# A change to a kernel

A Trainium2 kernel in Tile for eight cores. Each change is traced through the code before it is run; then its result is given, and at the end why.

## The inputs

From the reference program:

~~~python
D_MODEL = 1024
BATCH = 1
SEQ = 256
DEPTH = 2
HEAD_DIM = 64
A_Q_HEADS = 8
A_KV_HEADS = 2
B_GROUPS = ((128, 1), (512, 4), (2048, 16))
B_HEADS = 4
N_B = len(B_GROUPS)
D_FF = 4 * D_MODEL
GRID_W = 64
ROPE_THETA = 10000.0
Q_BLOCK = 128
EPS = 1e-6
A_Q_W = A_Q_HEADS * HEAD_DIM
A_KV_W = A_KV_HEADS * HEAD_DIM
B_W = B_HEADS * HEAD_DIM
IN_SIZES = [A_Q_W, A_KV_W, A_KV_W] + [B_W] * (3 * N_B) + [D_MODEL, D_MODEL]
IN_W = sum(IN_SIZES)
IN_SPLITS = [int(v) for v in np.cumsum(IN_SIZES)[:-1]]
kernel_name = "hybrid_gqa_axial_dilated_gated_encoder"
_drawn_inputs = setup_float32
def setup_float32(seed: int = 0) -> dict:
    key = jax.random.key(0)
    ks = jax.random.split(key, 16)
    f = jnp.float32
    nrm = lambda k, shape, fan: jax.random.normal(k, shape, f) * (fan ** -0.5)
    return {
        "x": jax.random.normal(ks[0], (BATCH, SEQ, D_MODEL), f),
        "c": jax.random.normal(ks[1], (BATCH, D_MODEL), f),
        "w_ada": nrm(ks[2], (DEPTH, D_MODEL, 6 * D_MODEL), D_MODEL),
        "b_ada": 0.02 * jax.random.normal(ks[3], (DEPTH, 6 * D_MODEL), f),
        "g_mix": 1.0 + 0.05 * jax.random.normal(ks[4], (DEPTH, D_MODEL), f),
        "g_mlp": 1.0 + 0.05 * jax.random.normal(ks[5], (DEPTH, D_MODEL), f),
        "w_in": nrm(ks[6], (DEPTH, D_MODEL, IN_W), D_MODEL),
        "q_norm_a": 1.0 + 0.05 * jax.random.normal(ks[7], (DEPTH, HEAD_DIM), f),
        "k_norm_a": 1.0 + 0.05 * jax.random.normal(ks[8], (DEPTH, HEAD_DIM), f),
        "q_norm_b": 1.0 + 0.05 * jax.random.normal(ks[9], (DEPTH, N_B, HEAD_DIM), f),
        "k_norm_b": 1.0 + 0.05 * jax.random.normal(ks[10], (DEPTH, N_B, HEAD_DIM), f),
        "w_branch_a": nrm(ks[11], (DEPTH, A_Q_W, D_MODEL), A_Q_W),
        "w_branch_b": nrm(ks[12], (DEPTH, B_W, D_MODEL), B_W),
        "w_out": nrm(ks[13], (DEPTH, D_MODEL, D_MODEL), D_MODEL),
        "w_ff1": nrm(ks[14], (DEPTH, D_MODEL, D_FF), D_MODEL),
        "w_ff2": nrm(ks[15], (DEPTH, D_FF, D_MODEL), D_FF),
    }
def setup_float32(seed=0):
    import zlib
    import numpy as np
    out = dict(_drawn_inputs(seed))
    spreads = {}
    factors = {'g_mix': 4.752, 'q_norm_a': 8.0, 'k_norm_a': 8.0, 'q_norm_b': 8.0, 'k_norm_b': 8.0}
    for name, (base, spread) in spreads.items():
        noise = np.random.default_rng([zlib.crc32(name.encode()), seed]).standard_normal(out[name].shape)
        drawn = base * np.exp(spread * noise) if base else spread * noise
        out[name] = __import__('jax').numpy.asarray(drawn.astype(out[name].dtype))
    for name, factor in factors.items():
        out[name] = (out[name] * factor).astype(out[name].dtype)
    return out
def setup_inputs():
    return {k: jnp.asarray(v).astype(jnp.bfloat16) for k, v in setup_float32(0).items()}
~~~

## The kernel

This version passes the check below. Parts that the changes do not touch are left out, as marked.

~~~python
import numpy as np
import ml_dtypes
import concourse.bass as bass
import concourse.tile as tile
from concourse import mybir
GROUPS = [list(range(8))]
AF = mybir.ActivationFunctionType
OP = mybir.AluOpType
AX = mybir.AxisListType
ET = mybir.EngineType
BF = mybir.dt.bfloat16
F16 = mybir.dt.float16
# ... lines 13 to 22 left out
def _const_table():
    pos = np.arange(256)
    def cs(p, dim):
# ... lines 26 to 29 left out
    cc, cs_ = cs(pos % 64, 32)
    bc, bs = cs(pos, 64)
# ... lines 32 to 56 left out
def _body(tc, nc, ins, out, const_d, mask_d, sb, ps):
    sp, act, dve, pe, pool_e = nc.sync, nc.scalar, nc.vector, nc.tensor, nc.gpsimd
    spid = sp.partition_id()
    gpid = pool_e.partition_id()
    def S(name, shape, dt=F32, tag=None):
        return sb.tile(shape, dt, name=name, tag=tag or name)
    def P1(name, shape, dt=F32):
        return ps.tile(shape, dt, name=name, tag="s", bufs=6)
    def P2(name, shape, dt=F32):
        return ps.tile(shape, dt, name=name, tag="d", bufs=1)
    def load(eng, after=None, **kw):
        d = eng.dma_start(**kw)
        if after is not None:
            tc.add_manual_dep(d.ins, after.ins.name, mybir.DependencyInfo(mybir.DependencyClass.Sync, mybir.DependencyReason.DATA), reason="paced load")
        return d
    ones = S("ones", [128, 512], BF)
# ... lines 73 to 75 left out
    def warm(n):
        wt = P1("warm", [128, 512])
        for _ in range(n):
            pe.matmul(wt[:], ones[:, 0:128], ones[:], start=True, stop=True)
# ... lines 80 to 82 left out
    cT = S("cT", [128, 1], BF)
    act.dma_start(out=cT[:], in_=ins["c"].rearrange("a b -> b a"))
    xr = S("xr", [128, 2, 1024], BF, "mg")
    act.dma_start(out=xr[:, 0, :], in_=ins["x"][0, 0:128, :])
    act.preload_act_table_set("natural_log_exp_and_others")
# ... lines 88 to 98 stand in the diff
    pool_e.dma_start(out=gh[:, :, 1:4, :], in_=one(ins["k_norm_b"][:, :, :]))
# ... lines 100 to 108 stand in the diff
    kv64 = (spid // 4) * 64
    p64 = spid * 64
# ... lines 111 to 127 left out
    w_in = [None, None]
    regroups = []
    def load_win(l, pieces, after=None):
        src = ins["w_in"][l].rearrange("(k p) f -> p k f", p=128)
        for nm in pieces:
            o, s, n = WIN[nm]
            if nm in ("ka", "qa"):
                stg = S(f"stg{nm}", [128, 8, 64], BF)
                load(sp, after, out=stg[:], in_=src[:, :, bass.ds(s, n)])
                mk = lambda e, o=o, n=n, stg=stg: e.tensor_copy(
                    w_in[l][:, :, o:o + n].rearrange("p k (h b d) -> p k h b d", h=2, b=2),
                    stg[:].rearrange("p k (b h d) -> p k h b d", h=2, b=2))
                regroups.append(mk)
            else:
                load(sp, after, out=w_in[l][:, :, o:o + n], in_=src[:, :, bass.ds(s, n)])
            after = None
    QK = ["ka", "qa", "kb0", "kb1", "kb2", "qb1", "qb2", "qb0"]
    V = ["va", "vb0", "vb1", "vb2"]
    G = ["ga", "gb"]
    w_in[0] = S("w_in0", [128, 8, 1024], BF, "w_in")
    load_win(0, QK[:2])
    mask = S("mask", [128, 768], BF)
    xo = S("xo", [128, 2, 128], BF)
    def load_ada(t, l, lo, n, after=None):
        for i in range(0, n, 8):
            load(sp, after, out=t[:, 128 * i:128 * i + 1024], in_=ins["w_ada"][l, :, 128 * (lo + i):128 * (lo + i) + 1024])
            after = None
    wadaB = S("wadaB", [128, 4096], BF)
    wbA, wbB, wo, f1, f2 = [], [], [], [], []
# ... lines 157 to 164 left out
        sp.dma_start(out=o[:], in_=ins["w_out"][l].rearrange("(k p) f -> p k f", p=128)[:, :, c128])
# ... lines 166 to 172 left out
    def load_f1(l, lo, hi, after=None):
        f1src = ins["w_ff1"][l].rearrange("(k p) f -> p k f", p=128)
        for i in range(lo, hi):
            load(sp, after, out=f1[l][:, 2 * i:2 * i + 2, :], in_=f1src[:, 2 * i:2 * i + 2, :])
            after = None
    def load_f2(l, lo, hi, after=None):
        f2src = ins["w_ff2"][l].rearrange("(k p) f -> p k f", p=128)
        for i in range(lo, hi):
            load(sp, after, out=f2[l][:, i, :], in_=f2src[:, i, :])
            after = None
    alloc_mlp(0)
    def load_rest0(after):
        load_win(0, QK[3:5], after=after)
        sp.dma_start(out=ropet[:], in_=const_d[:, 0:512])
        load_win(0, QK[5:])
        sp.dma_start(out=mask[:], in_=mask_d[bass.ds((spid % 2) * 128, 128), :])
        load_win(0, V + G)
        load_ada(wadaB, 0, 16, 32)
        load_ada(wadaA, 1, 0, 16)
        load_proj(0)
        sp.dma_start(out=xo[:], in_=ins["x"][0].rearrange("(t p) f -> p t f", p=128)[:, :, bass.ds(spid * 128, 128)])
        load_f1(0, 0, 2)
    ones32 = S("ones32", [128, 128])
    pool_e.memset(ones32[:], 1.0)
    id16 = S("id16", [128, 128], F16)
# ... lines 198 to 208 stand in the diff
    act.activation(sg[:, 1:2], sg[:, 0:1], AF.Exp, scale=-1.0)
    act.activation(sg[:, 2:3], sg[:, 1:2], AF.Ln, bias=1.0)
    act.activation(sg[:, 3:4], sg[:, 2:3], AF.Exp, scale=-1.0)
    ca = S("ca", [128, 1])
    dve.tensor_mul(ca[:], cT[:], sg[:, 3:4])
# ... lines 214 to 220 stand in the diff
        part = S(f"adas_{name}", [128, n])
# ... lines 222 to 228 stand in the diff
        m = dve.tensor_reduce(r[:], g[:].rearrange("p r j -> p j r"), AX.X, OP.add)
# ... lines 230 to 236 stand in the diff
    rst = S("rst", [128, 2])
    def rstd(t):
        act.activation(rst[:, t:t + 1], ss[:, t:t + 1], AF.Ln, scale=1.0 / 1024, bias=eps[:])
        act.activation(rst[:, t:t + 1], rst[:, t:t + 1], AF.Exp, scale=-0.5)
    act.activation(junk[:], xr[:, 0, :], AF.Square, accum_out=ss[:, 0:1])
    rstd(0)
# ... lines 243 to 251 stand in the diff
    act.mul(xn[:, 1, 512:1024], xr[:, 1, 512:1024], rst[:, 1:2])
    gc = S("gc", [128, 2, 8, 64])
    def gains(l):
        gp = P1(f"gainp{l}", [128, 8, 64])
        pe.matmul(gp[:], ones[0:1, 0:128], gh[:, l].rearrange("p a d -> p (a d)"), start=True, stop=True)
        for i in (0, 4):
            act.activation(gc[:, l, i, :].rearrange("p (h b d) -> p h b d", h=2, b=2),
                           gp[:, i, :].rearrange("p (b h d) -> p h b d", h=2, b=2), AF.Copy, scale=1.0 if i == 0 else 0.125)
        act.copy(gc[:, l, 1:4, :], gp[:, 1:4, :])
        act.activation(gc[:, l, 5:8, :], gp[:, 5:8, :], AF.Copy, scale=0.125)
    xT = [P1(f"xT{i}", [128, 2, 256]) for i in range(4)]
    vT = S("vT", [128, 128])
    vTp = P1("vTp", [128, 128], BF)
# ... lines 265 to 276 stand in the diff
            Gt = S(f"G{i}{l}", [128, 2, 5, 64], F32 if l == 0 else F16)
            for lo, n, tab in ((0, 1, 0), (1, 3, 2), (4, 1, 0)):
                sh = (128, 2, n, 64)
                pool_e.tensor_tensor(Gt[:, :, lo:lo + n, :], gc[:, l, lo:lo + n, :].unsqueeze(1).to_broadcast(sh),
                                     rope[:, :, tab + i:tab + i + 1, :].to_broadcast(sh), OP.mult)
            O = S(f"O{i}{l}", [128, 3, 64], F32 if l == 0 else F16)
            pool_e.tensor_tensor(O[:], gc[:, l, 5:8, :],
# ... lines 284 to 287 left out
    ada_reduce("A", gA, 16, ada[0][:, 0:16], vT[:, 0:16])
    s0 = S("s0", [128, 8])
    dve.scalar_tensor_tensor(s0[:], ada[0][:, 8:16], 1.0, vT[:, 96:104], OP.add, OP.mult)
    for mk in regroups:
# ... lines 292 to 301 stand in the diff
    gains(1)
    tabs = [rope_tables(0), None]
    half = bass.ds((ppid % 2) * 128, 128)
    state = {}
    def own_scale(name, l, col, gcol):
        s = S(name, [128, 1])
        dve.scalar_tensor_tensor(s[:], ada[l][:, bass.ds(vpid + col, 1)], 1.0, vT[:, bass.ds(vpid + gcol, 1)], OP.add, OP.mult)
        return s
    def ada_rest(l, xres):
        s2 = own_scale(f"s2_{l}", l, 32, 112 + 8 * l)
        sh2 = S(f"sh2_{l}", [128, 8], F16)
        dve.tensor_copy(sh2[:], ada[l][:, 24:32])
        own = S(f"own_{l}", [128, 3])
        dve.tensor_copy(own[:, 0:1], ada[l][:, bass.ds(vpid + 16, 1)])
        dve.tensor_scalar(own[:, 1:2], ada[l][:, bass.ds(vpid + 40, 1)], 64.0, None, OP.mult)
        dve.tensor_mul(own[:, 2:3], own[:, 0:1], s2[:])
        xrs = S(f"xrs{l}", [128, 2, 128])
        dve.tensor_scalar(xrs[:], xres[:], s2[:], None, OP.mult)
# ... lines 320 to 350 stand in the diff
        yield gb
# ... lines 352 to 364 stand in the diff
        vs = S(f"vs{name}", [128, 2])
# ... lines 366 to 373 stand in the diff
    def as_row(name, sd):
        rp = P1(f"rp{name}", [1, 256])
        for t in range(2):
            pe.transpose(rp[:, 128 * t:128 * t + 128], sd[:, t:t + 1], id32)
# ... lines 378 to 392 stand in the diff
        lastk = l == 0
        w = w_in[l]
        rows = [slice(0, 128), slice(128, 256)]
        if l == 0:
            passes = (hhi, hlo)
            hid = lambda a, k, t: a[:, k, rows[t]]
            hid_all = lambda k: hhi[:, k, :].rearrange("p (t f) -> p t f", t=2)
            hid_own = lambda a, k: a[:, k, bass.ds((ppid % 2) * 128, 128)]
        else:
            passes = (xg,)
            hid = lambda a, k, t: a[:, t, k, :]
# ... lines 404 to 410 stand in the diff
                m = pe.matmul(p[:], rows_of(hf, k), w[:, k, lo:hi], start=(k == 0 and i == 0),
                              stop=(lastk and k == 7 and i == len(passes) - 1))
            return m
        half_t = [lambda a, k, t=t: hid(a, k, t) for t in range(2)]
        epsb = [eps[:], eps[:], eps[:]]
        row = None
        if l == 0:
            for k in range(8):
                proj(qk[0], half_t[0], 0, 320, k)
                if k < 4:
                    proj(qk[1], half_t[1], 0, 320, k)
            for k in range(4, 8):
                proj(qk[1], half_t[1], 0, 320, k)
            for k in range(8):
# ... lines 425 to 444 stand in the diff
            rbg = on_columns("g", rrow, pool_e)
            next(rbg)
        G0, O0, G1, O1 = tabs[l]
        kT = S(f"kT{l}", [128, 2, 256], dt, "kT")
        qaT = S(f"qaT{l}", [64, 256], dt, "qaT")
        qbT = S(f"qbT{l}", [128, 2, 128], dt, "qbT")
        class Head:
            pass
        def nr_load(nm, p, n, eb):
            H = Head()
            H.nm, H.n, H.tg = nm, n, nm[1:]
            q = S(f"q{nm}", [128, n, 64], dt, f"q{H.tg}")
            act.copy(q[:].rearrange("p h d -> p (h d)"), p[:])
            H.pv = q[:]
            H.sq, H.ms, H.eb = S(f"sq{nm}", [128, n, 64], F32, f"sq{H.tg}"), S(f"ms{nm}", [128, n]), eb
            H.t1 = S(f"t1{nm}", [128, n, 64], dt, f"t1{H.tg}")
            H.t2 = S(f"t2{nm}", [128, n, 64], dt, f"t2{H.tg}")
            H.f = S(f"f{nm}", [128, n, 64], dt, f"f{H.tg}")
            H.fin = S(f"fin{nm}", [128, n, 64], dt, f"fin{H.tg}")
            return H
        def nr_square(H, accum):
            if accum:
                for i in range(H.n):
                    act.activation(H.sq[:, i, :], H.pv[:, i, :], AF.Square, accum_out=H.ms[:, i:i + 1])
                nr_scale(H)
            else:
                act.activation(H.sq[:], H.pv, AF.Square)
        def nr_sum(H):
            dve.tensor_reduce(H.ms[:], H.sq[:], AX.X, OP.add)
            nr_scale(H)
# ... lines 475 to 477 left out
        def nr_mul(t, H, C):
            dve.tensor_tensor(t[:], H.pv, C, OP.mult)
        def nr_add(H, eng):
            for h in range(2):
                eng.tensor_tensor(H.f[:, :, 32 * h:32 * h + 32], H.t1[:, :, 32 * h:32 * h + 32], H.t2[:, :, 32 - 32 * h:64 - 32 * h], OP.add)
        def nr_fin(H):
            dve.tensor_tensor(H.fin[:], H.f[:], H.ms[:].unsqueeze(2).to_broadcast((128, H.n, 64)), OP.mult)
# ... lines 485 to 496 stand in the diff
                dve.tensor_scalar(v16[:, t, :], vp[:, t, :], rrow[:, t:t + 1], None, OP.mult)
# ... lines 498 to 505 stand in the diff
                    m = m.rearrange("p h (s f) -> p s h f", s=2)
                pe.matmul(o, w[:, k, 768 + 128 * g:896 + 128 * g], m, start=(k == 0 and g == 0), stop=(k == 7 and g == 1))
        gt = [S(f"gt{l}{g}", [128, 2, 128], F32, f"gt{g}") for g in range(2)]
        def gate_in(g):
            if l == 0:
                dve.tensor_scalar(gt[g][:], gp[:, g], -40.0, None, OP.max)
# ... lines 512 to 518 left out
        def k_transposes(t, fin):
            tp = P1(f"tp{l}{t}", [128, 3, 128], dt)
            pe.transpose(tp[:, 0, :], fin[:, 0:128], idt)
            pe.transpose(tp[0:64, 2, :], fin[:, 256:320], idt)
            pe.transpose(tp[:, 1, :], fin[:, 128:256], idt)
            act.copy(kT[:, :, 128 * t:128 * t + 128], tp[:, 0:2, :])
            act.copy(qaT[:, 128 * t:128 * t + 128], tp[0:64, 2, :])
        mx = S(f"mx{l}", [128, 3])
# ... lines 527 to 599 stand in the diff
        for t in range(2):
            for c in range(2):
                pe.matmul(ptA[:, c, t, :], PA[:, t, 128 * c:128 * c + 128], dgs[:, t, :], start=True, stop=True)
        act.copy(PAT[:], ptA[:])
        dve.reciprocal(rs[:, 2:3], sm[:, 2:3])
        dve.tensor_scalar(dgs[:, 2, :], id16[:], rs[:, 2:3], None, OP.mult)
        values_scale(1, act)
        gate_in(0)
        ptB = [P1(f"ptB{l}{j}", [128, 3, 128]) for j in range(2)]
        for c in range(6):
            pe.matmul(ptB[c // 3][:, c % 3, :], PB[:, 128 * c:128 * c + 128], dgs[:, 2, :], start=True, stop=True)
        dve.tensor_copy(PBT[:, 0:3], ptB[0][:])
        act.copy(PBT[:, 3:6], ptB[1][:])
        opA = P1(f"opA{l}", [128, 128])
        for t in range(2):
            for c in range(2):
                pe.matmul(opA[64 * t:64 * t + 64, :], v16[:, c, 0:64], PAT[:, c, t, :], start=(c == 0), stop=(c == 1))
        osA = S(f"osA{l}", [128, 128], F16)
        osB = S(f"osB{l}", [128, 64], F16)
        dve.tensor_copy(osA[:], opA[:])
        opB = P1(f"opB{l}", [128, 64])
        for s in range(2):
            for i, g in enumerate((0, 2, 1)):
                for c in range(2):
                    n = 2 * i + c
                    pe.matmul(opB[64 * s:64 * s + 64, :], v16[:, c, 64 + 64 * g:128 + 64 * g], PBT[:, n, 64 * s:64 * s + 64], start=(n == 0), stop=(n == 5))
        m = dve.tensor_copy(osB[:], opB[:])
# ... lines 627 to 642 stand in the diff
                pe.transpose(xop[:, t, :], xo[:, t, :], idb[:])
# ... lines 644 to 650 stand in the diff
                pe.matmul(y[:, t, 0:128], wbA[l][64 * t:64 * t + 64, r, :], ogA[64 * t:64 * t + 64, r, :], start=(r == 0), stop=(r == 7))
        for hf in range(2):
            for hh in range(4):
                for s in range(2):
                    pe.matmul(y[:, s, 128 + 64 * hf:192 + 64 * hf], wbB[l][64 * s:64 * s + 64, hh, :], ogB[64 * s:64 * s + 64, 2 * hh + hf, :], start=(hh == 0), stop=(hh == 3))
        m4 = S(f"m4{l}", [128, 2, 2, 128], F32, "m4")
        mix = S(f"mix{l}", [128, 2, 128], F16)
        sf = lambda ap: ap.rearrange("p (s f) -> p s f", s=2)
        for h in range(2):
# ... lines 660 to 668 stand in the diff
        sh2, own, xrs = state[l]
        xps = [P1(f"xp{l}{t}", [128, 128]) for t in range(2)]
        x1s = S(f"x1s{l}", [128, 2, 128], F16)
        x1 = S(f"x1{l}", [128, 2, 128])
        st = Stats(f"m{l}", x1)
        for t in range(2):
            for k in range(8):
# ... lines 676 to 696 stand in the diff
            sh1 = S("sh1_1", [128, 8], F16)
            dve.tensor_copy(sh1[:], ada[1][:, 0:8])
            state["sh1"] = sh1
            own1 = S("own1", [128, 1])
            dve.tensor_mul(own1[:], own[:, 1:2], s1[:])
            x1m = S("x1m", [128, 2, 128])
            dve.tensor_scalar(x1m[:], x1[:], s1[:], None, OP.mult)
        u = S(f"u{l}", [128, 2, 4, 128], F16, "u")
        ups = [P1(f"up{l}{t}", [128, 4, 128]) for t in range(2)]
# ... lines 706 to 735 stand in the diff
                    pe.matmul(p[:, d - d0, :], f2[l][:, k, 128 * d:128 * d + 128], u[:, t, k, :], start=(k == 0 and (d == d0 or len(ks) == 4)), stop=(k == 3 and (len(ks) == 4 or d == ds_[-1])))
        p00 = P1(f"pp{l}00", [128, 4, 128])
        ff2(0, p00, 0, range(4), range(2))
        ff2(0, p00, 0, range(4), range(2, 4))
        act.copy(po[:, 0, 0:4, :], p00[:])
        p01 = P1(f"pp{l}01", [128, 2, 128])
        ff2(0, p01, 4, range(4, 6), range(4))
# ... lines 743 to 749 stand in the diff
        p11 = P1(f"pp{l}11", [128, 2, 128])
        ff2(1, p11, 4, range(4, 6), range(4))
        act.copy(po[:, 1, 4:6, :], p11[:])
# ... lines 753 to 763 stand in the diff
            x2 = S("x2", [128, 2, 128])
            st = Stats("a1", x2)
            for t in range(2):
                for r in range(8):
                    pe.matmul(sps[t][:], id16[:], pr[:, t, r, :], start=(r == 0), stop=(r == 7))
# ... lines 769 to 804 stand in the diff
    layer(1, xg1, sg1, x2)
~~~

## The check

Each version is built for the chip and then run in the instruction-level simulator with its race detector on. The run must end, and the outputs must be finite and agree with the reference within bounds. A version can fail by a data race, a semaphore race, a deadlock, NaN or inf, wrong values, a read of memory that it has not written, or a refusal by the build. The simulator fills memory that was never written with NaN and refuses most reads of bytes that still belong to an earlier tile. Tile gives a tile its slot at its first write; tiles of one tag take their slots in the order in which the code first writes them, while other ready work may be reordered; a deadlock over slots is found when the kernel is built. The race detector takes semaphore waits and drains, with what follows from them, as order. Queue order serves between TensorE's matmuls and transposes, except in the row-tile case below; on another engine it does not order a compute instruction's write after an earlier compute instruction's read, whatever the distance. It also counts as data races, when nothing orders them, two engines on one PSUM bank and 32-partition quadrant, reads included; two matmuls from different row tiles of one tiling mode into one bank and quadrant; and two Pool instructions in which different Q7 cores both read or both write the same 16 partitions, the cores being counted from each operand's start partition. A wait on an engine's compute instruction covers its earlier compute instructions. Most reads of SBUF or PSUM bytes last written under another tensor's name are refused, padding included.

## Change 1, to the kernel above

~~~diff
--- before.py
+++ after.py
@@ -88,11 +88,14 @@
     wadaA = S("wadaA", [128, 2048], BF)
     for i in range(2):
         sp.dma_start(out=wadaA[:, 1024 * i:1024 * i + 1024], in_=ins["w_ada"][0, :, 1024 * i:1024 * i + 1024])
-    sp.dma_start(out=xr[:, 1, :], in_=ins["x"][0, 128:256, :])
     id32t = S("id32", [128, 128], F32)
     sp.dma_start(out=id32t[:], in_=const_d[:, 512:640])
     id32 = id32t[:]
     vec = S("vec", [128, 128], BF)
+    sp.dma_start(out=vec[0:96, :], in_=ins["b_ada"].rearrange("l (j p) -> (l j) p", p=128))
+    sp.dma_start(out=vec[96:112, :], in_=ins["g_mix"].rearrange("l (j p) -> (l j) p", p=128))
+    sp.dma_start(out=vec[112:128, :], in_=ins["g_mlp"].rearrange("l (j p) -> (l j) p", p=128))
+    sp.dma_start(out=xr[:, 1, :], in_=ins["x"][0, 128:256, :])
     gh = S("gh", [1, 2, 8, 64], BF)
     one = lambda ap: ap.unsqueeze(0)
     pool_e.dma_start(out=gh[:, :, 0, :], in_=one(ins["k_norm_a"][:, :]))
@@ -100,9 +103,6 @@
     pool_e.dma_start(out=gh[:, :, 4, :], in_=one(ins["q_norm_a"][:, :]))
     pool_e.dma_start(out=gh[:, :, 5:7, :], in_=one(ins["q_norm_b"][:, 1:3]))
     pool_e.dma_start(out=gh[:, :, 7, :], in_=one(ins["q_norm_b"][:, 0]))
-    pool_e.dma_start(out=vec[0:96, :], in_=ins["b_ada"].rearrange("l (j p) -> (l j) p", p=128))
-    pool_e.dma_start(out=vec[96:112, :], in_=ins["g_mix"].rearrange("l (j p) -> (l j) p", p=128))
-    pool_e.dma_start(out=vec[112:128, :], in_=ins["g_mlp"].rearrange("l (j p) -> (l j) p", p=128))
     ropet = S("ropet", [128, 512], F32)
     rope = ropet[:].rearrange("p (t a d) -> p t a d", t=2, a=4)
     h64 = (spid // 2) * 64
@@ -198,11 +198,21 @@
     pool_e.tensor_copy(id16[:], id32)
     idb = S("idb", [128, 128], BF)
     pool_e.tensor_copy(idb[:], id32)
-    def exchange(*parts):
-        with tc.collective(replica_groups=GROUPS, shared_outs=[p[0] for p in parts], sems=len(parts)) as cc:
-            incs = [cc.remote_dma_broadcast_einops(dst, src, remote_sem=sem, **kw) for sem, (dst, src, kw) in zip(cc.sems, parts)]
-            for sem, inc, (dst, _, _) in zip(cc.sems, incs, parts):
-                cc.wait_inc(sem, inc, acquire=[dst])
+    class Exchange:
+        def __init__(self, outs, sends):
+            self.open = tc.collective(replica_groups=GROUPS, shared_outs=outs, sems=sends)
+            self.cc = self.open.__enter__()
+            self.sems = list(self.cc.sems)
+        def send(self, *parts):
+            got = []
+            for dst, src, kw in parts:
+                sem = self.sems.pop(0)
+                got.append((sem, self.cc.remote_dma_broadcast_einops(dst, src, remote_sem=sem, **kw), dst))
+            for sem, inc, dst in got:
+                self.cc.wait_inc(sem, inc, acquire=[dst])
+        def close(self):
+            assert not self.sems
+            self.open.__exit__(None, None, None)
     GATHER = dict(repeat="R p f -> S p R f")
     sg = S("sg", [128, 4])
     dve.tensor_scalar(sg[:, 0:1], cT[:], -40.0, None, OP.max)
@@ -214,7 +224,7 @@
     chl = S("chl", [128, 2], F16)
     dve.tensor_copy(chl[:, 0:1], ca[:])
     dve.tensor_sub(chl[:, 1:2], ca[:], chl[:, 0:1])
-    def ada_part(name, wt, n):
+    def ada_part(name, wt, n, g=None):
         p = P1(f"adap_{name}", [128, n, 2])
         for j in range(n):
             pe.matmul(p[:, j, :], wt[:, 128 * j:128 * j + 128], chl[:], start=True, stop=True)
@@ -222,7 +232,8 @@
         m = dve.tensor_reduce(part[:], p[:], AX.X, OP.add)
         if name == "A":
             load_rest0(m)
-        g = S(f"adag_{name}", [128, 8, n])
+        if g is None:
+            g = S(f"adag_{name}", [128, 8, n])
         return g, (g[:], part[:], GATHER), m
     def ada_reduce(name, g, n, dst, bias):
         r = S(f"adar_{name}", [128, n])
@@ -230,7 +241,7 @@
         dve.tensor_add(dst, r[:], bias)
         return m
     junk = S("junk", [128, 1024], BF, "wadaB")
-    junk2 = S("junk2", [128, 1024], BF, "x1g")
+    junk2 = S("junk2", [128, 512], BF, "pr")
     ss = S("ss", [128, 3])
     xnh = S("xnh", [128, 4096], F32, "x16")
     xn = xnh[:, 0:2048].rearrange("p (t f) -> p t f", t=2)
@@ -243,9 +254,11 @@
     m = dve.tensor_scalar(xn[:, 0, :], xr[:, 0, :], rst[:, 0:1], None, OP.mult)
     load_win(0, QK[2:3], after=m)
     gA, eA, _ = ada_part("A", wadaA, 16)
-    exchange(eA)
+    ex = Exchange([gA[:]], 1)
+    ex.send(eA)
+    ex.close()
     act.activation(junk[:, 0:512], xr[:, 1, 0:512], AF.Square, accum_out=ss[:, 1:2])
-    dve.scalar_tensor_tensor(junk2[:, 0:512], xr[:, 1, 512:1024], 1.0, xr[:, 1, 512:1024], OP.mult, OP.mult, accum_out=ss[:, 2:3])
+    dve.scalar_tensor_tensor(junk2[:], xr[:, 1, 512:1024], 1.0, xr[:, 1, 512:1024], OP.mult, OP.mult, accum_out=ss[:, 2:3])
     dve.tensor_add(ss[:, 1:2], ss[:, 1:2], ss[:, 2:3])
     rstd(1)
     dve.tensor_scalar(xn[:, 1, 0:512], xr[:, 1, 0:512], rst[:, 1:2], None, OP.mult)
@@ -265,12 +278,12 @@
     def x_transposes(t):
         for k in range(8):
             pe.transpose(xT[k // 2][:, k % 2, 128 * t:128 * t + 128], xn[:, t, 128 * k:128 * k + 128], id32)
-    gains(0)
     x_transposes(0)
     pe.transpose(vTp[:], vec[:], idb[:])
+    warm(3)
     x_transposes(1)
     dve.tensor_copy(vT[:], vTp[:])
-    warm(3)
+    warm(4)
     def rope_tables(l):
         tabs = []
         for i in range(2):
@@ -292,10 +305,12 @@
         mk(dve)
     regroups.clear()
     h32 = xnh[:, 2048:4096].rearrange("p (k f) -> p k f", k=8)
-    hhi = S("hhi", [128, 8, 256], F16, "x1g")
+    hhi = S("hhi", [128, 8, 256], F16, "x2g")
     hlo = S("hlo", [128, 8, 256], F16, "po")
     for k in range(8):
         m = act.activation(h32[:, k, :], xT[k // 2][:, k % 2, :], AF.Identity, scale=s0[:, k:k + 1], bias=ada[0][:, k:k + 1])
+        if k == 3:
+            gains(0)
     for lo, hi in ((0, 1), (1, 2), (2, 4), (4, 6), (6, 7), (7, 8)):
         dve.tensor_copy(hhi[:, lo:hi, :], h32[:, lo:hi, :])
         dve.tensor_sub(hlo[:, lo:hi, :], h32[:, lo:hi, :], hhi[:, lo:hi, :])
@@ -320,31 +335,34 @@
         state[l] = (sh2, own, xrs)
     def bias_mlp(l):
         sh2 = state[l][0]
-        bp = P1(f"b1p{l}", [1, 512])
-        b1 = S(f"b1_{l}", [1, 512], F16)
-        for k in range(8):
-            pe.matmul(bp[:], sh2[:, k:k + 1], f1[l][:, k, :], start=(k == 0), stop=(k == 7))
-            if k == 2:
-                yield None
-        act.copy(b1[:], bp[:])
-        yield b1
+        bp = P1(f"b1p{l}", [128, 4])
+        for j in range(4):
+            for k in range(8):
+                pe.matmul(bp[:, j:j + 1], f1[l][:, k, 128 * j:128 * j + 128], sh2[:, k:k + 1], start=(k == 0), stop=(k == 7))
+        b1 = S(f"b1_{l}", [128, 4])
+        act.activation(b1[:], bp[:], AF.Copy, scale=0.125)
+        return b1
     def bias_in():
         sh1 = state["sh1"]
         b = S("bin", [1, 768], F16)
-        for lo, hi in ((0, 512), (512, 768)):
-            bp = P1(f"binp{lo}", [1, hi - lo])
+        def column(p, c, o):
             for k in range(8):
-                pe.matmul(bp[:], sh1[:, k:k + 1], w_in[1][:, k, lo:hi], start=(k == 0), stop=(k == 7))
-                if lo == 0 and k == 4:
-                    yield
-            if lo:
-                yield
-            act.copy(b[:, lo:hi], bp[:])
+                pe.matmul(p[:, c:c + 1], w_in[1][:, k, o:o + 128], sh1[:, k:k + 1], start=(k == 0), stop=(k == 7))
+        for lo, n in ((0, 4), (512, 2)):
+            cp = P1(f"bcol{lo}", [128, n])
+            for c in range(n):
+                column(cp, c, lo + 128 * c)
+            cs = S(f"bcs{lo}", [128, n], F16)
+            act.copy(cs[:], cp[:])
+            yield
+            rp = P1(f"brow{lo}", [1, n, 128], F16)
+            for c in range(n):
+                pe.transpose(rp[:, c, :], cs[:, c:c + 1], id16[:])
+            act.copy(b[:, lo:lo + 128 * n], rp[:].rearrange("p c f -> p (c f)"))
             yield b
         gbp = P1("gbp", [128, 2])
         for g in range(2):
-            for k in range(8):
-                pe.matmul(gbp[:, g:g + 1], w_in[1][:, k, 768 + 128 * g:896 + 128 * g], sh1[:, k:k + 1], start=(k == 0), stop=(k == 7))
+            column(gbp, g, 768 + 128 * g)
         yield
         gb = S("gbias", [128, 2])
         act.copy(gb[:], gbp[:])
@@ -352,13 +370,13 @@
     class Stats:
         def __init__(self, name, x):
             self.name, self.x = name, x
-            self.sq = S(f"sqx{name}", [128, 2, 128], F32, "sqx")
+            self.sq = S(f"sqx{name}", [128, 2, 128], BF, "sqx")
         def square(self, t):
-            act.activation(self.sq[:, t, :], self.x[:, t, :], AF.Square)
+            return act.activation(self.sq[:, t, :], self.x[:, t, :], AF.Square)
         def send(self):
             vp = P1(f"vps{self.name}", [128, 2])
             for t in range(2):
-                pe.matmul(vp[:, t:t + 1], self.sq[:, t, :], ones32[:, 0:1], start=True, stop=True)
+                pe.matmul(vp[:, t:t + 1], self.sq[:, t, :], ones[:, 0:1], start=True, stop=True)
             sv = S(f"sv{self.name}", [128, 2])
             return sv, dve.tensor_copy(sv[:], vp[:])
     def recv_stats(name, g):
@@ -366,8 +384,10 @@
         dve.tensor_reduce(vs[:], g[:].rearrange("p r t -> p t r"), AX.X, OP.add)
         ln = S(f"ln{name}", [128, 2])
         act.activation(ln[:], vs[:], AF.Ln, scale=1.0 / 1024, bias=eps[:])
-        sd = S(f"sd{name}", [128, 2])
-        act.activation(sd[:], ln[:], AF.Exp, scale=0.5)
+        sd = None
+        if not name.startswith("m"):
+            sd = S(f"sd{name}", [128, 2])
+            act.activation(sd[:], ln[:], AF.Exp, scale=0.5)
         rr = S(f"rr{name}", [128, 2])
         act.activation(rr[:], ln[:], AF.Exp, scale=-0.5)
         return vs, rr, sd
@@ -378,15 +398,20 @@
         row = S(f"row{name}", [1, 256], F16)
         act.copy(row[:], rp[:])
         return row
-    def on_columns(name, col, eng):
+    def on_columns(name, col, eng, scale=1.0):
         dd = S(f"dd{name}", [128, 2, 128], F16, "dd")
         for t in range(2):
-            eng.tensor_scalar(dd[:, t, :], id16[:], col[:, t:t + 1], None, OP.mult)
+            eng.tensor_scalar(dd[:, t, :], id16[:], col[:, t:t + 1], scale, OP.mult, OP.mult)
         yield
         bp = P1(f"bc{name}", [128, 256])
         pe.matmul(bp[:], ones[:, 0:128], dd[:].rearrange("p t f -> p (t f)"), start=True, stop=True)
         yield bp
     hsf = lambda ap: ap.rearrange("p (h s f) -> p s h f", h=2, s=2)
+    def masks(l):
+        sc = P2(f"sc{l}", [128, 2, 512])
+        pe.matmul(sc[:, 0, :], idb[:], mask[:, 0:512], start=True, stop=False)
+        pe.matmul(sc[:, 1, 0:256], idb[:], mask[:, 512:768], start=True, stop=False)
+        return sc
     def layer(l, xg, sgat, xres):
         dt = F32 if l == 0 else F16
         idt = id32 if l == 0 else id16[:]
@@ -404,7 +429,7 @@
             hid_all = lambda k: xg[:, :, k, :]
             hid_own = lambda a, k: a[:, bass.ds(ppid % 2, 1), k, :].rearrange("p t f -> p (t f)")
         src = passes[0]
-        qk = [P1(f"qk{l}{t}", [128, 320]) for t in range(2)]
+        qk = [P1(f"qk{l}{t}", [128, 320]) for t in range(2)] if l == 0 else [state["qk0"], P1("qk11", [128, 320])]
         qb = P1(f"qb{l}", [128, 192])
         def proj(p, rows_of, lo, hi, k):
             for i, hf in enumerate(passes):
@@ -425,20 +450,21 @@
                 proj(qb, hid_own, 320, 512, k)
         else:
             brow = state["brow"]
-            for k in range(8):
+            for k in range(4, 8):
                 proj(qk[0], half_t[0], 0, 320, k)
-            for k in range(3):
-                proj(qk[1], half_t[1], 0, 320, k)
             vs, rrow, sd = recv_stats("a1", sgat)
+            proj(qk[1], half_t[1], 0, 320, 0)
             row = as_row("a1", sd)
             ev = S("ev", [128, 3])
             dve.tensor_scalar(ev[:, 0:2], vs[:], EPS / 1024, EPS * EPS, OP.mult, OP.add)
             dve.tensor_copy(ev[:, 2:3], ev[:, bass.ds(vpid % 2, 1)])
             epsb = [ev[:, 0:1], ev[:, 1:2], ev[:, 2:3]]
-            for k in range(3, 8):
+            for k in range(1, 5):
                 proj(qk[1], half_t[1], 0, 320, k)
-            for t in range(2):
-                pe.matmul(qk[t][:], row[:, rows[t]], brow[:, 0:320], start=False, stop=True)
+            pe.matmul(qk[0][:], row[:, rows[0]], brow[:, 0:320], start=False, stop=True)
+            for k in range(5, 8):
+                proj(qk[1], half_t[1], 0, 320, k)
+            pe.matmul(qk[1][:], row[:, rows[1]], brow[:, 0:320], start=False, stop=True)
             for k in range(8):
                 proj(qb, hid_own, 320, 512, k)
             pe.matmul(qb[:], row[:, half], brow[:, 320:512], start=False, stop=True)
@@ -485,12 +511,12 @@
             return H.fin[:].rearrange("p h d -> p (h d)")
         vp = P1(f"vp{l}", [128, 2, 256])
         v16 = S(f"v16{l}", [128, 2, 256], F16, "v16")
-        def values(t):
-            for k in range(8):
+        def values(t, lo=0, hi=8):
+            for k in range(lo, hi):
                 pe.matmul(vp[:, t, :], hid(src, k, t), w[:, k, 512:768], start=(k == 0 and t == 0), stop=(lastk and t == 1 and k == 7))
         def values_scale(t, eng):
             if l == 0:
-                dve.tensor_copy(v16[:, t, :], vp[:, t, :])
+                (act.copy if eng is act else dve.tensor_copy)(v16[:, t, :], vp[:, t, :])
             elif eng is act:
                 act.mul(v16[:, t, :], vp[:, t, :], rrow[:, t:t + 1])
             else:
@@ -498,8 +524,8 @@
         def values_bias():
             for t in range(2):
                 pe.matmul(vp[:, t, :], row[:, rows[t]], brow[:, 512:768], start=False, stop=(t == 1))
-        def gate(g):
-            for k in range(8):
+        def gate(g, lo=0, hi=8):
+            for k in range(lo, hi):
                 o, m = gp[:, g], hid_all(k)
                 if g == 1:
                     o = o.rearrange("p s (h f) -> p s h f", h=2)
@@ -527,73 +553,98 @@
         sm = S(f"sm{l}", [128, 3])
         PA = S(f"PA{l}", [128, 2, 256], F16, "PA")
         PB = S(f"PB{l}", [128, 768], F16, "PB")
-        sc = P2(f"sc{l}", [128, 2, 512])
+        sc = masks(l) if l == 0 else state["sc"]
         scB = sc[:].rearrange("p b f -> p (b f)")[:, 0:768]
-        pe.matmul(sc[:, 0, :], idb[:], mask[:, 0:512], start=True, stop=False)
-        pe.matmul(sc[:, 1, 0:256], idb[:], mask[:, 512:768], start=True, stop=False)
-        if l == 1:
-            next(state["bi"])
         values(0)
         H0 = nr_load(f"{l}0", qk[0], 5, epsb[0])
         nr_square(H0, False)
-        H1 = nr_load(f"{l}1", qk[1], 5, epsb[1])
         nr_mul(H0.t1, H0, G0[:, 0])
         nr_mul(H0.t2, H0, G1[:, 0])
+        H1 = nr_load(f"{l}1", qk[1], 5, epsb[1])
+        if l == 1:
+            nr_square(H1, False)
         nr_sum(H0)
         nr_add(H0, dve)
-        nr_square(H1, True)
+        if l == 0:
+            nr_square(H1, True)
+        Ho = nr_load(f"{l}o", qb, 3, epsb[2])
+        nr_square(Ho, False)
         nr_mul(H1.t1, H1, G0[:, 1])
+        if l == 1:
+            nr_sum(H1)
         fin0 = nr_fin(H0)
         nr_mul(H1.t2, H1, G1[:, 1])
         nr_add(H1, dve)
-        Ho = nr_load(f"{l}o", qb, 3, epsb[2])
+        if l == 1:
+            nr_mul(Ho.t1, Ho, O0[:])
+            nr_sum(Ho)
         k_transposes(0, fin0)
-        nr_square(Ho, True)
+        if l == 1:
+            values(1)
         fin1 = nr_fin(H1)
-        nr_mul(Ho.t1, Ho, O0[:])
+        if l == 0:
+            nr_sum(Ho)
+            nr_mul(Ho.t1, Ho, O0[:])
         nr_mul(Ho.t2, Ho, O1[:])
         nr_add(Ho, dve)
         fino = nr_fin(Ho)
-        values(1)
-        if l == 1:
+        k_transposes(1, fin1)
+        gp = P1(f"gp{l}", [128, 2, 2, 128])
+        if l == 0:
+            values(1)
+        else:
             next(state["bi"])
-        k_transposes(1, fin1)
+            gate(0, 0, 4)
         tpo = P1(f"tpo{l}", [128, 2, 128], dt)
         pe.transpose(tpo[:, 0, :], fino[:, 0:128], idt)
         pe.transpose(tpo[64:128, 1, :], fino[:, 128:192], idt)
         dve.tensor_copy(qbT[:, 0, :], tpo[:, 0, :])
         dve.tensor_copy(qbT[64:128, 1, :], tpo[64:128, 1, :])
         if l == 1:
+            next(state["bi"])
+        scA = P1(f"scA{l}", [128, 2, 256])
+        for t in range(2):
+            pe.matmul(scA[:, t, :], qaT[:, rows[t]], kT[0:64, 0, :], start=True, stop=True)
+        dve.tensor_reduce(mx[:, 0:2], scA[:], AX.X, OP.max, negate=True)
+        ogA = S(f"ogA{l}", [128, 8, 128], F16, "ogA")
+        ogB = S(f"ogB{l}", [128, 8, 64], F16, "ogB")
+        mg = S(f"mg{l}", [128, 2, 8, 128], F16, "mg")
+        x1g = S(f"x1g{l}", [128, 2, 8, 128], F16, "x1g")
+        sgm = S(f"sgm{l}", [128, 8, 2])
+        gB = S(f"adag_B{l}", [128, 8, 32])
+        outs_ = [ogA[:], ogB[:], gB[:]]
+        if l == 0:
+            gC = S("adag_C", [128, 8, 16])
+            outs_.append(gC[:])
+        ex = Exchange(outs_ + [mg[:, 0], mg[:, 1], x1g[:, 0], x1g[:, 1], sgm[:]], 9 if l == 0 else 8)
+        pe.matmul(sc[:, 0, 256:512], qbT[64:128, 0, :], kT[64:128, 1, :], start=False, stop=False)
+        pe.matmul(sc[:, 1, 0:256], qbT[0:64, 0, :], kT[0:64, 1, :], start=False, stop=True)
+        pe.matmul(sc[:, 0, 0:256], qbT[64:128, 1, :], kT[64:128, 0, :], start=False, stop=True)
+        if l == 1:
+            values_bias()
+            gate(0, 4, 8)
+            gate(1)
             rbp = next(rbg)
             next(state["bi"])
+        for t in range(2):
+            act.activation(PA[:, t, :], scA[:, t, :], AF.Exp, bias=mx[:, t:t + 1], accum_out=sm[:, t:t + 1])
+        dve.tensor_reduce(mx[:, 2:3], scB, AX.X, OP.max, negate=True)
+        act.activation(PB[:], scB, AF.Exp, bias=mx[:, 2:3], accum_out=sm[:, 2:3])
+        if l == 0:
+            gate(0)
+        else:
             rb = S("rb", [128, 2, 2, 128])
             act.copy(rb[:, :, 0, :], rbp[:].rearrange("p (s f) -> p s f", s=2))
             act.copy(rb[:, :, 1, :].rearrange("p s (h f) -> p s h f", h=2), hsf(rbp[:]))
             state["gbias"] = next(state["bi"])
-        else:
-            warm(1)
-        scA = P1(f"scA{l}", [128, 2, 256])
-        for t in range(2):
-            pe.matmul(scA[:, t, :], qaT[:, rows[t]], kT[0:64, 0, :], start=True, stop=True)
-        dve.tensor_reduce(mx[:, 0:2], scA[:], AX.X, OP.max, negate=True)
-        pe.matmul(sc[:, 0, 256:512], qbT[64:128, 0, :], kT[64:128, 1, :], start=False, stop=False)
-        pe.matmul(sc[:, 1, 0:256], qbT[0:64, 0, :], kT[0:64, 1, :], start=False, stop=True)
-        pe.matmul(sc[:, 0, 0:256], qbT[64:128, 1, :], kT[64:128, 0, :], start=False, stop=True)
-        for t in range(2):
-            act.activation(PA[:, t, :], scA[:, t, :], AF.Exp, bias=mx[:, t:t + 1], accum_out=sm[:, t:t + 1])
-        dve.tensor_reduce(mx[:, 2:3], scB, AX.X, OP.max, negate=True)
-        act.activation(PB[:], scB, AF.Exp, bias=mx[:, 2:3], accum_out=sm[:, 2:3])
-        if l == 1:
-            values_bias()
-        gp = P1(f"gp{l}", [128, 2, 2, 128])
-        gate(0)
-        gate(1)
         rs = S(f"rs{l}", [128, 3])
         dgs = S(f"dgs{l}", [128, 3, 128], F16, "dgs")
         dve.reciprocal(rs[:, 0:2], sm[:, 0:2])
         for t in range(2):
             dve.tensor_scalar(dgs[:, t, :], id16[:], rs[:, t:t + 1], None, OP.mult)
         values_scale(0, dve)
+        if l == 0:
+            gate(1)
         PAT = S(f"PAT{l}", [128, 2, 2, 128], F16, "PAT")
         PBT = S(f"PBT{l}", [128, 6, 128], F16, "PBT")
         ptA = P1(f"ptA{l}", [128, 2, 2, 128])
@@ -627,16 +678,13 @@
         if l == 0:
             load_f1(l, 2, 4, after=m)
         else:
-            load_f2(l, 0, 4, after=m)
-        ogA = S(f"ogA{l}", [128, 8, 128], F16, "ogA")
-        ogB = S(f"ogB{l}", [128, 8, 64], F16, "ogB")
+            load_f2(l, 0, 2, after=m)
         gate_in(1)
         gate_out()
-        gB, eB, m = ada_part(f"B{l}", wadaB, 32)
-        if l == 0:
-            load_f2(l, 0, 2, after=m)
-            gC, eC, _ = ada_part("C", wadaA, 16)
-            exchange((ogA[:], osA[:], GATHER), (ogB[:], osB[:], GATHER), eB, eC)
+        gB, eB, m = ada_part(f"B{l}", wadaB, 32, gB)
+        if l == 0:
+            gC, eC, _ = ada_part("C", wadaA, 16, gC)
+            ex.send((ogA[:], osA[:], GATHER), (ogB[:], osB[:], GATHER), eB, eC)
             tabs[1] = rope_tables(1)
             xop = P1("xop", [128, 2, 128], BF)
             for t in range(2):
@@ -644,7 +692,7 @@
             xres = S("xres0", [128, 2, 128])
             dve.tensor_copy(xres[:], xop[:])
         else:
-            exchange((ogA[:], osA[:], GATHER), (ogB[:], osB[:], GATHER), eB)
+            ex.send((ogA[:], osA[:], GATHER), (ogB[:], osB[:], GATHER), eB)
         y = P2(f"y{l}", [128, 2, 512])
         for r in range(8):
             for t in range(2):
@@ -660,9 +708,11 @@
             q = slice(64 * h, 64 * h + 64)
             dve.tensor_tensor(m4[:, 0, h, :], y[:, h, 0:128], gt[0][:, h, :], OP.mult)
             dve.tensor_tensor(m4[:, 1, :, q], y[:, :, 128 + 64 * h:192 + 64 * h], gt[1][:, :, q], OP.mult)
-            dve.tensor_tensor(sf(mix[:, h, :]), sf(m4[:, 0, h, :]), m4[:, 1, :, q], OP.add)
-        mg = S(f"mg{l}", [128, 2, 8, 128], F16, "mg")
-        exchange(*[(mg[:, h], mix[:, h, :], GATHER) for h in range(2)])
+            m = dve.tensor_tensor(sf(mix[:, h, :]), sf(m4[:, 0, h, :]), m4[:, 1, :, q], OP.add)
+        if l == 0:
+            load_f2(l, 0, 1, after=m)
+        ex.send(*[(mg[:, h], mix[:, h, :], GATHER) for h in range(2)])
+        warm(3)
         warm(5)
         ada_reduce(f"B{l}", gB, 32, ada[l][:, 16:48], vT[:, 48 * l + 16:48 * l + 48])
         ada_rest(l, xres)
@@ -676,21 +726,18 @@
                 pe.matmul(xps[t][:], wo[l][:, k, :], mg[:, t, k, :], start=(k == 0), stop=(k == 7))
             dve.scalar_tensor_tensor(x1s[:, t, :], xps[t][:], own[:, 2:3], xrs[:, t, :], OP.mult, OP.add)
             dve.scalar_tensor_tensor(x1[:, t, :], xps[t][:], own[:, 0:1], xres[:, t, :], OP.mult, OP.add)
-            st.square(t)
-        bm = bias_mlp(l)
-        next(bm)
-        sv, m = st.send()
-        b1 = next(bm)
-        if l == 0:
-            load_f2(l, 2, 4, after=m)
+            m = st.square(t)
+        b1 = bias_mlp(l)
+        sv, _ = st.send()
+        load_f2(l, 1 if l == 0 else 2, 4, after=m)
+        if l == 0:
             w_in[1] = S("w_in1", [128, 8, 1024], BF)
             load_win(1, QK)
             for mk in regroups:
                 mk(pool_e)
             regroups.clear()
-        x1g = S(f"x1g{l}", [128, 2, 8, 128], F16, "x1g")
-        sgm = S(f"sgm{l}", [128, 8, 2])
-        exchange(*[(x1g[:, t], x1s[:, t, :], GATHER) for t in range(2)], (sgm[:], sv[:], GATHER))
+        ex.send(*[(x1g[:, t], x1s[:, t, :], GATHER) for t in range(2)], (sgm[:], sv[:], GATHER))
+        ex.close()
         if l == 0:
             ada_reduce("C", gC, 16, ada[1][:, 0:16], vT[:, 48:64])
             s1 = own_scale("s1_1", 1, 8, 104)
@@ -706,30 +753,35 @@
         def ff1(t, js):
             for j in js:
                 for k in range(8):
-                    pe.matmul(ups[t][:, j, :], f1[l][:, k, 128 * j:128 * j + 128], x1g[:, t, k, :], start=(k == 0 and j == 0), stop=False)
+                    pe.matmul(ups[t][:, j, :], f1[l][:, k, 128 * j:128 * j + 128], x1g[:, t, k, :], start=(k == 0 and j == 0), stop=(k == 7 and j == 3))
         def ff1_end(t):
-            for j in range(4):
-                pe.matmul(ups[t][:, j, :], b1[:, 128 * j:128 * j + 128], row2[:, rows[t]], start=False, stop=(j == 3))
             ru = S(f"ru{l}{t}", [128, 4, 128], F16)
             for h in range(2):
                 a = slice(2 * h, 2 * h + 2)
-                act.activation(ru[:, a], ups[t][:, a], AF.Relu, scale=0.125)
-                dve.tensor_tensor(ru[:, a], ru[:, a], r16[:, rows[t]].unsqueeze(1).to_broadcast((128, 2, 128)), OP.mult)
+                dve.tensor_tensor(ru[:, a], ups[t][:, a], r16[:, rows[t]].unsqueeze(1).to_broadcast((128, 2, 128)), OP.mult)
+            for h in range(2):
+                a = slice(2 * h, 2 * h + 2)
+                act.activation(ru[:, 2 * h, :], ru[:, 2 * h, :], AF.Relu, bias=b1[:, 2 * h:2 * h + 1])
+                dve.tensor_scalar(ru[:, 2 * h + 1, :], ru[:, 2 * h + 1, :], b1[:, 2 * h + 1:2 * h + 2], 0.0, OP.add, OP.max)
                 dve.tensor_mul(u[:, t, a], ru[:, a], ru[:, a])
         ff1(0, range(4))
-        ff1(1, range(1))
-        vs2, rr2, sd2 = recv_stats(f"m{l}", sgm)
-        bc = on_columns(f"m{l}", rr2, dve)
+        vs2, rr2, _ = recv_stats(f"m{l}", sgm)
+        bc = on_columns(f"m{l}", rr2, dve, 0.125)
         next(bc)
-        row2 = as_row(f"m{l}", sd2)
         r16 = S(f"r16{l}", [128, 256], F16)
         act.copy(r16[:], next(bc)[:])
-        ff1(1, range(1, 2))
         ff1_end(0)
-        ff1(1, range(2, 4))
+        ff1(1, range(4))
         ff1_end(1)
         po = S(f"po{l}", [128, 2, 8, 128], F16, "po")
         pr = S(f"pr{l}", [128, 2, 8, 128], F16, "pr")
+        if l == 0:
+            x2g = S("x2g", [128, 2, 8, 128], F16, "x2g")
+            sga = S("sga", [128, 8, 2])
+            ex = Exchange([pr[:, 0], pr[:, 1], x2g[:, 0], x2g[:, 1], sga[:]], 5)
+        else:
+            fg = S("fg", [128, 2, 8, 128], BF, "mg")
+            ex = Exchange([pr[:, 0], pr[:, 1], fg[:, 0], fg[:, 1]], 4)
         def ff2(t, p, d0, ds_, ks):
             for d in ds_:
                 for k in ks:
@@ -743,7 +795,17 @@
         dve.tensor_copy(po[:, 0, 4:6, :], p01[:])
         p02 = P1(f"pp{l}02", [128, 2, 128])
         ff2(0, p02, 6, range(6, 8), range(4))
-        act.copy(po[:, 0, 6:8, :], p02[:])
+        m = act.copy(po[:, 0, 6:8, :], p02[:])
+        if l == 0:
+            load_win(1, V[:1], after=m)
+        if l == 1:
+            dg = S("dg", [128, 128], F16)
+            dve.tensor_scalar(dg[:], id32, own[:, 1:2], None, OP.mult)
+            x1rp = P1("x1rp", [128, 2, 128])
+            for t in range(2):
+                pe.transpose(x1rp[:, t, :], x1[:, t, :], id32)
+            x1r = S("x1r", [128, 2, 128])
+            act.copy(x1r[:], x1rp[:])
         p10 = P1(f"pp{l}10", [128, 4, 128])
         ff2(1, p10, 0, range(4), range(4))
         dve.tensor_copy(po[:, 1, 0:4, :], p10[:])
@@ -753,11 +815,10 @@
         p12 = P1(f"pp{l}12", [128, 2, 128])
         ff2(1, p12, 6, range(6, 8), range(4))
         m = act.copy(po[:, 1, 6:8, :], p12[:])
-        exchange(*[(pr[:, t], po[:, t], dict(rearrange="R p S f -> S p R f")) for t in range(2)])
-        if l == 0:
+        ex.send(*[(pr[:, t], po[:, t], dict(rearrange="R p S f -> S p R f")) for t in range(2)])
+        if l == 0:
+            load_win(1, V[1:2], after=m)
             bi = bias_in()
-        else:
-            warm(4)
         sps = [P1(f"sum{l}{t}", [128, 128]) for t in range(2)]
         if l == 0:
             x2s = S("x2s", [128, 2, 128], F16)
@@ -769,36 +830,34 @@
                 if t == 0:
                     next(bi)
                 todo = [(x2s, own1[:], x1m), (x2, own[:, 1:2], x1)]
-                for o, a, b in todo if t == 0 else todo[::-1]:
+                for o, a, b in todo:
                     dve.scalar_tensor_tensor(o[:, t, :], sps[t][:], a, b[:, t, :], OP.mult, OP.add)
                 st.square(t)
+            ex.send(*[(x2g[:, t], x2s[:, t, :], GATHER) for t in range(2)])
+            state["sc"] = masks(1)
+            sv2, m = st.send()
             state["brow"] = next(bi)
             state["bi"] = bi
-            sv2, m = st.send()
-            load_win(1, V + G, after=m)
+            load_win(1, V[2:] + G, after=m)
             load_ada(wadaB, 1, 16, 32)
             load_proj(1)
             alloc_mlp(1)
             load_f1(1, 0, 4)
-            x2g = S("x2g", [128, 2, 8, 128], F16, "x1g")
-            sga = S("sga", [128, 8, 2])
-            exchange(*[(x2g[:, t], x2s[:, t, :], GATHER) for t in range(2)], (sga[:], sv2[:], GATHER))
+            ex.send((sga[:], sv2[:], GATHER))
+            ex.close()
+            state["qk0"] = P1("qk10", [128, 320])
+            for k in range(4):
+                pe.matmul(state["qk0"][:], x2g[:, 0, k, :], w_in[1][:, k, 0:320], start=(k == 0), stop=False)
             return x2g, sga, x2
-        dg = S("dg", [128, 128], F16)
-        dve.tensor_scalar(dg[:], id32, own[:, 1:2], None, OP.mult)
-        x1rp = P1("x1rp", [128, 2, 128])
-        for t in range(2):
-            pe.transpose(x1rp[:, t, :], x1[:, t, :], id32)
-        x1r = S("x1r", [128, 2, 128])
-        act.copy(x1r[:], x1rp[:])
-        warm(4)
         fs = S("fs", [128, 2, 128], BF)
-        fg = S("fg", [128, 2, 8, 128], BF, "mg")
         for t in range(2):
             for r in range(8):
                 pe.matmul(sps[t][:], pr[:, t, r, :], dg[:], start=(r == 0), stop=(r == 7))
             dve.tensor_tensor(fs[:, t, :], sps[t][:], x1r[:, t, :], OP.add)
-        exchange(*[(fg[:, t], fs[:, t, :], GATHER) for t in range(2)])
+            if t == 0:
+                warm(4)
+        ex.send(*[(fg[:, t], fs[:, t, :], GATHER) for t in range(2)])
+        ex.close()
         for t, e in ((0, sp), (1, act)):
             e.dma_start(out=out[0, 128 * t:128 * t + 128, :], in_=fg[:, t].rearrange("p r f -> p (r f)"))
     xg1, sg1, x2 = layer(0, None, None, None)
~~~

### Trace

1. The diff, in order.
- Loads: `vec`'s three DMAs move from Pool to SP; `xr[:, 1]` loads after them.
- `Exchange`: a collective held open over several sends, one semaphore per part.
- `ada_part` accepts a ready `g`. `junk2` goes to tag `pr`, 512 wide.
- `gains(0)` moves to k == 3 of the `h32` loop; `warm` counts change; `hhi` goes to tag `x2g`.
- `bias_mlp` produces columns `[128, 4]`; `bias_in` produces columns and transposes them to a row.
- `Stats.sq` becomes BF against `ones`; `recv_stats` omits `sd` for "m"; `on_columns` gets `scale`.
- `masks`, `qk10` and the first four projections of layer 1 move to the end of layer 0.
- Attention order: squares, values, gates and the generator steps move.
- `Exchange` with 9/8 semaphores in attention, 5/4 in the MLP; `f2` and `w_in1` loads are split.
- `ff1_end`: multiply by `r16`, then bias and relu. `dg`, `x1r`, `fg` move up.

2. Are all bytes of `vec` and `xr` written before their reads? `vec[0:96]`, `[96:112]`, `[112:128]` cover 128 partitions, before `pe.transpose(vTp[:], vec[:], idb[:])`. `xr[:, 1, :]` is still written whole before the squares. Completion is followed per tile.

3. Semaphore counts. First exchange: `Exchange([gA[:]], 1)`, one part. Layer 0 attention: 4 (ogA, ogB, eB, eC) + 2 (mg) + 3 (x1g twice, sgm) = 9, matching `9 if l == 0`. Layer 1: 3 + 2 + 3 = 8. MLP: 2 + 2 + 1 = 5 and 2 + 2 = 4. `pop(0)` gives each part its own semaphore, so no two broadcasts of one collective meet one wait; `assert not self.sems` holds at every `close`.

4. Can a peer write into an output still in use, now that outputs are declared early?
- `mg0` follows `xr` (last read `act.mul(xn[:, 1, 512:1024], ...)`, before layer 0).
- `x1g0` has no predecessor now; `x1g1` follows `x1g0`, last read by layer 0's `ff1`.
- `ogA1`, `ogB1` follow tiles read into `y0`.
- `pr0` follows `junk2`; `pr1` follows `pr0`, read by the `sps` sums of layer 0.
- `x2g` follows `hhi`, whose last reads are the layer 0 projections, values and gates, long before the open.
- `fg` follows `mg1`, read by `xps` before the open.
Every old reader precedes the open in program order and none waits on a send of that collective, so neither a cycle nor an unordered overwrite is visible. The internals of `tc.collective` are not printed; the opens do not nest, since each `close` precedes the next construction.

5. Can Pool lock against peers? In `send`, all broadcasts come before the waits. The x2g wait precedes the `sga` send, but x2g arrival needs only the peers' x2g sends and the opened outputs. No cross-core cycle.

6. The `bias_in` generator. Yields: (1) after `bcs0`, (2) `b` with 0:512 filled, (3) after `bcs512`, (4) `b` filled to 768, (5) after `gbp`, (6) `gb`. Calls: t == 0 in the sums takes 1; `state["brow"]` takes 2; after `k_transposes(1, fin1)` takes 3; after the `qbT` copies takes 4; after `next(rbg)` takes 5; `state["gbias"]` takes 6. Layer 1 reads `brow[:, 0:320]` and `[320:512]` after 2. `values_bias()` reads `[512:768]` after 4. Nothing unwritten is read.

7. Its PSUM arithmetic. `column` runs k = 0..7 for one column before the next, so the later `start`, which by the Trainium skill's PSUM page clears written bits over the whole bank and not data, meets only finished columns. The transposes send F16 `[128, 1]` to F16 `[1, 128]` at offsets 0, 256, 512, 768 bytes: even runs on word boundaries, as that page wants for 2-byte transposes. The row copies cover 512 and 256 elements.

8. Weights of those columns: `va` is loaded after `po02`, `vb0` after `po12`, `V[2:] + G` after `send`; with QK that covers all of `w_in[1]`. Yields 3 and 5 are emitted after those writes. The waits sit on SP and point at work that needs only earlier loads. `f2`: layer 0 loads 0..1 then 1..4; layer 1 loads 0..2 then 2..4. All four rows, once each, before `ff2`.

9. Is the MLP algebra kept? Old: relu(0.125(ups + b·sd))·rr. New: relu(ups·(0.125 rr) + 0.125 b). With sd·rr = 1 these agree. `r16` carries 0.125 from `on_columns(..., 0.125)`; `b1` from `scale=0.125`. `b1[p, j]` comes from f1 column 128j+p, exactly `ups[:, j, :]`'s partition. The loop takes even j on ScalarE and odd j on VectorE; h = 0, 1 covers 0..3. Each multiply has one PSUM input, which VectorE allows. `stop=(k == 7 and j == 3)` ends the now shorter group; j > 0 starts on bits that j = 0 cleared.

10. BF squares: vp = sum over 128 partitions into fp32 PSUM, relative rounding of each square at most about 2^-8 and averaging over 1024 terms. Both operands are BF. No accumulator output is BF. Numerically small.

11. `qk10`: `start=(k == 0)` for k = 0..3 on `x2g[:, 0, k, :]`, the same operand that `hid` gives; layer 1 adds k = 4..7 with start False, then the row. `qk11` gets k 0, then 1..4, then 5..7, then its row. No other matmul enters those banks.

12. `sc1`: the one two-bank `d` slot is used in the order sc0, y0, sc1, y1. `masks(1)` needs `y0` released by the m4 products, which are earlier. The mask groups stay open in their own banks until the score matmuls add with start False. The row tiles per bank are unchanged: both bank 0 scores at partition 64, bank 1's at 0.

13. Do the six `s` slots run into a cycle? Preamble: xT0..3, vTp, warm = 6; the next warm takes the finished warm's or vTp's slot; `gainp0` takes vTp's. End of layer 0: sum00, bcol0, sum01, vpsa1, brow0, qk10, each evacuated by an earlier emitted copy except qk10. Layer 1: qk10, qk11, rpa1, qb1, vp1, tp10 = 6, with rpa1 already copied to `row`. tp11 follows the qk copies. Then vp1, gp1, tpo1, brow512, scA1, bcg = 6, and gbp takes tpo1's or brow512's, both copied out earlier. ptA1 follows scA1's exps. No tile waits on a later reader's input.

14. Head order. Layer 1: H1 squared plainly, `nr_sum(H1)` before `nr_fin(H1)`; Ho has t1, sum, t2, add, fin. Layer 0: H1 by accumulators, Ho's sum after fin1 but before `fino`. Scratch tags differ by "0", "1", "o". `values(1)` runs once in either layer, before `values_bias` or `values_scale(1, act)`. `gp` is created before `gate(0, 0, 4)`; gate pieces cover 0..8 for both g. `rb` and `gbias` are set before `gate_in(0)`, whose layer 1 body is left out.

15. `gains(0)`: its gc rows are written before `tabs = [rope_tables(0), None]`. On ScalarE it stands between k = 3 and k = 4 and waits only for a TensorE matmul on `gh`. That closes.

16. Space: the new `x2g` tag adds 4096 bytes; b1 gives back about 2016, the two MLP rows 1024, sqx 512. Growth is near half a KiB; the total cannot be formed.

17. Weighing: no fault followed through. The riskiest new access is peers' early writes into held-open outputs, mainly `x2g` over `hhi` and `fg` over `mg1`; the old tiles' last reads precede `ex = Exchange(...)`, and `wait_inc(sem, inc, acquire=[dst])` precedes each read. The residual risk is how `tc.collective` treats a long open body. The forecast is a pass.

Verdict before the run: it passes the check (chance of passing: 75 in 100).

### Result

The version passed the check.

## Why change 1 passed

A near version read memory that it had not written, or went out of bounds:

~~~text
concourse.bass_interp.WorkerFailure: Worker process crashed during simulation: 1 (exit code 1), 2 (exit code 1), 3 (exit code 1), 4 (exit code 1), 5 (exit code 1), 6 (exit code 1), 7 (exit code 1), 8 (exit code 1)
Worker 1 raised RuntimeError: Attempt to read data for sbuf tensor x2g_928 (id: 131) accessed memory that's potentially conflicting with
- hhi_286 (line 62, id: 44)
(The other workers' errors are in this exception's `raised`, and on stderr.)
~~~

From that version to this one (the hunks that bear on the fault; 11 others are left out):

~~~diff
--- before.py
+++ after.py
@@ -827,10 +831,9 @@
                     next(bi)
                 todo = [(x2s, own1[:], x1m), (x2, own[:, 1:2], x1)]
-                for o, a, b in todo if t == 0 else todo[::-1]:
+                for o, a, b in todo:
                     dve.scalar_tensor_tensor(o[:, t, :], sps[t][:], a, b[:, t, :], OP.mult, OP.add)
                 st.square(t)
-            state["qk0"] = P1("qk10", [128, 320])
-            for k in range(4):
-                pe.matmul(state["qk0"][:], x2g[:, 0, k, :], w_in[1][:, k, 0:320], start=(k == 0), stop=False)
+            ex.send(*[(x2g[:, t], x2s[:, t, :], GATHER) for t in range(2)])
+            state["sc"] = masks(1)
             sv2, m = st.send()
             state["brow"] = next(bi)
@@ -841,6 +844,9 @@
             alloc_mlp(1)
             load_f1(1, 0, 4)
-            ex.send(*[(x2g[:, t], x2s[:, t, :], GATHER) for t in range(2)], (sga[:], sv2[:], GATHER))
+            ex.send((sga[:], sv2[:], GATHER))
             ex.close()
+            state["qk0"] = P1("qk10", [128, 320])
+            for k in range(4):
+                pe.matmul(state["qk0"][:], x2g[:, 0, k, :], w_in[1][:, k, 0:320], start=(k == 0), stop=False)
             return x2g, sga, x2
         fs = S("fs", [128, 2, 128], BF)
~~~

The easiest break was the early projection into `qk10`, which reads `x2g[:, 0, k, :]` inside layer 0. It is right because `ex.send(*[(x2g[:, t], x2s[:, t, :], GATHER) for t in range(2)])` comes before it. Each part calls `wait_inc(sem, inc, acquire=[dst])`, which holds no engine but makes this core's later reads of the acquired buffer wait for the announced count.

In the near version the four `qk10` matmuls stood before the only send of `x2g`. No push into `x2g` and no acquire preceded them, so nothing made them wait for the gather. `x2g` and `hhi` share the tag `x2g`, so those bytes still belonged to `hhi`. The message names exactly this: a read of `x2g_928` conflicting with `hhi_286`. The passing version puts both sends and `ex.close()` ahead of the matmuls, and sends `x2g` before `st.send()`.

The deciding rule comes from the code (send before read) and the message (most reads of bytes still owned by an earlier tile are refused, this matmul's among them), with the settled meaning of `wait_inc`. The chip was not run.

The trace in hindsight. Step 17 decided it by naming `x2g` over `hhi` and the acquire line. Step 11 took `x2g` as filled without placing its send, which is the order the near version had wrong; step 4 looked at peers' early writes instead. Step 5 is false where it treats "The x2g wait precedes the `sga` send" as something that could lock Pool: this `wait_inc` executes nothing and holds no engine. Its conclusion stands. Step 13 leaves out `bcol512`, written at the third `next` and copied to `bcs512`; the freedom from a cycle is unharmed. The counts 9, 8, 5, 4, the six yields and the 4096, 2016, 1024 and 512 bytes recount. The run settles the long-open collective and space. Steps 4 and 17 rested on the unprinted `tc.collective`.

To carry over. When a projection is hoisted toward the end of the previous layer, check that the send whose acquire covers its gathered operand stands before it in the code. Declaring the buffer as an exchange output fills nothing.
